# A change to a kernel

A Trainium2 kernel in Tile. Each change is traced through the code before it is run; then its result is given, and at the end why.

## The inputs

From the reference program:

~~~python
D_MODEL = 1024
BATCH = 1
SEQ = 1024
DEPTH = 2
N_A_LAYERS = DEPTH // 2
N_B_LAYERS = DEPTH - N_A_LAYERS
M_EXPAND = 2
M_D_INNER = M_EXPAND * D_MODEL
M_HEADDIM = 64
M_HEADS = M_D_INNER // M_HEADDIM
M_GROUPS = 4
M_D_STATE = 128
M_D_CONV = 4
M_CHUNK = 128
M_CONV_DIM = M_D_INNER + 2 * M_GROUPS * M_D_STATE
M_IN_DIM = 2 * M_D_INNER + 2 * M_GROUPS * M_D_STATE + M_HEADS
SB_HEAD_DIM = 64
SB_HEADS = D_MODEL // SB_HEAD_DIM
SB_WIDTH = SB_HEADS * SB_HEAD_DIM
SB_BLOCK = 128
EPS = 1e-6
kernel_name = 'yoco_mamba2_stickbreaking_adaln'
_drawn_inputs = setup_inputs
def setup_inputs(seed: int = 0) -> dict:
    key = jax.random.key(seed)
    ks = jax.random.split(key, 24)
    f32 = jnp.float32
    def nrm(k, shape, fan_in, mult=1.0):
        return jax.random.normal(k, shape, f32) * (mult * fan_in ** -0.5)
    def gain(k, shape):
        return 1.0 + 0.05 * jax.random.normal(k, shape, f32)
    def small(k, shape):
        return 0.01 * jax.random.normal(k, shape, f32)
    x = jax.random.normal(ks[0], (BATCH, SEQ, D_MODEL), f32)
    c = jax.random.normal(ks[1], (BATCH, D_MODEL), f32)
    ada_w = nrm(ks[2], (DEPTH, D_MODEL, 3 * D_MODEL), D_MODEL, 0.5)
    ada_b = small(ks[3], (DEPTH, 3 * D_MODEL))
    norm_g = gain(ks[4], (DEPTH, D_MODEL))
    m_in_w = nrm(ks[5], (N_A_LAYERS, D_MODEL, M_IN_DIM), D_MODEL)
    m_conv_w = nrm(ks[6], (N_A_LAYERS, M_D_CONV, M_CONV_DIM), M_D_CONV)
    m_conv_b = small(ks[7], (N_A_LAYERS, M_CONV_DIM))
    dt0 = jnp.exp(jax.random.uniform(ks[8], (N_A_LAYERS, M_HEADS), f32,
                                     np.log(1e-3).astype(np.float32), np.log(1e-1).astype(np.float32)))
    m_dt_bias = dt0 + jnp.log(-jnp.expm1(-dt0))
    m_a_log = jnp.log(jax.random.uniform(ks[9], (N_A_LAYERS, M_HEADS), f32, 1.0, 16.0))
    m_d = 1.0 + 0.1 * jax.random.normal(ks[10], (N_A_LAYERS, M_HEADS), f32)
    m_norm_g = gain(ks[11], (N_A_LAYERS, M_D_INNER))
    m_out_w = nrm(ks[12], (N_A_LAYERS, M_D_INNER, D_MODEL), M_D_INNER)
    kv_ada_w = nrm(ks[13], (D_MODEL, 2 * D_MODEL), D_MODEL, 0.5)
    kv_ada_b = small(ks[14], (2 * D_MODEL,))
    kv_norm_g = gain(ks[15], (D_MODEL,))
    kv_w = nrm(ks[16], (D_MODEL, 2 * SB_WIDTH), D_MODEL)
    sb_in_w = nrm(ks[17], (N_B_LAYERS, D_MODEL, 2 * SB_WIDTH), D_MODEL)
    sb_out_w = nrm(ks[18], (N_B_LAYERS, SB_WIDTH, D_MODEL), SB_WIDTH)
    final_g = gain(ks[19], (D_MODEL,))
    return {'x': x, 'c': c, 'ada_w': ada_w, 'ada_b': ada_b, 'norm_g': norm_g,
            'm_in_w': m_in_w, 'm_conv_w': m_conv_w, 'm_conv_b': m_conv_b,
            'm_dt_bias': m_dt_bias, 'm_a_log': m_a_log, 'm_d': m_d,
            'm_norm_g': m_norm_g, 'm_out_w': m_out_w,
            'kv_ada_w': kv_ada_w, 'kv_ada_b': kv_ada_b, 'kv_norm_g': kv_norm_g, 'kv_w': kv_w,
            'sb_in_w': sb_in_w, 'sb_out_w': sb_out_w, 'final_g': final_g}
def setup_inputs(seed=0):
    import zlib
    import numpy as np
    out = dict(_drawn_inputs(seed))
    spreads = {}
    factors = {'ada_b': 4.536,
     'm_conv_b': 8.0,
     'm_d': 2.99,
     'm_norm_g': 3.998,
     'kv_ada_b': 8.0,
     'kv_norm_g': 7.829}
    for name, (base, spread) in spreads.items():
        noise = np.random.default_rng([zlib.crc32(name.encode()), seed]).standard_normal(out[name].shape)
        drawn = base * np.exp(spread * noise) if base else spread * noise
        out[name] = __import__('jax').numpy.asarray(drawn.astype(out[name].dtype))
    for name, factor in factors.items():
        out[name] = (out[name] * factor).astype(out[name].dtype)
    return out
~~~

## The kernel

This version passes the check below. Parts that the changes do not touch are left out, as marked.

~~~python
from contextlib import ExitStack
import numpy as np
import concourse.bacc as _bacc
import concourse.bass as bass
import concourse.tile as _tile
from concourse import mybir
from concourse._compat import with_exitstack
from concourse.bass_utils import run_bass_kernel_spmd as _run
from concourse.masks import make_identity
F32 = mybir.dt.float32
F32R = mybir.dt.float32r
AF = mybir.ActivationFunctionType
ALU = mybir.AluOpType
PSUM = bass.MemoryType.PSUM
DRAM = bass.MemoryType.DRAM
P = 128
D = 1024
T = 1024
ND = D // P
NH = 2
HT = T // NH
DI = 2048
G = 4
HPG = 8
NC_ = T // P
CPH = HT // P
EPS = 1e-6
LAG = 3
AVD = 1
NPRE = 5
VEC = {}
_o = 0
for _n, _w in (("c", 8), ("b_sh0", 8), ("b_sc0", 8), ("b_ga0", 8), ("b_kvsh", 8), ("b_kvsc", 8),
               ("b_sh1", 8), ("b_sc1", 8), ("b_ga1", 8), ("g0", 8), ("g1", 8), ("gkv", 8),
               ("gfin", 8), ("gm", 16), ("cw", 96), ("cb", 24), ("dsk", 16), ("dtb", 32),
               ("alog", 32)):
    VEC[_n] = (_o, _w)
    _o += _w
NV = _o
def f(ap):
    return ap.bitcast(F32)
@with_exitstack
def tile_trunk(ctx, tc, xT, vec, ada0, adar, wxbc, wwave, wdt, wz, wmo, wk, wv, wq, wqz, wso, out,
               dbg=None):
    nc = tc.nc
    V, S, Q, E, Y = nc.vector, nc.scalar, nc.gpsimd, nc.tensor, nc.sync
    def pool(es, name, bufs=1, **kw):
        return es.enter_context(tc.tile_pool(name=name, bufs=bufs, reuse_waits="tile", **kw))
    const = pool(ctx, "const")
    ident = const.tile([P, P], F32, name="ident")
    make_identity(nc, ident)
    ones = const.tile([P, P], F32, name="ones")
    Q.memset(ones, 1.0)
    tri = const.tile([P, P], F32, name="tri")
    Q.affine_select(out=tri, in_=ones, pattern=[[1, P]], compare_op=ALU.is_ge, fill=0.0, base=0,
                    channel_multiplier=-1)
    epsb = const.tile([P, 1], F32, name="epsb")
    Q.memset(epsb, EPS)
    vt = const.tile([P, NV], F32, name="vt")
    Y.dma_start(out=vt, in_=vec)
    def vv(n, i=None, m=1):
        o, w = VEC[n]
        if i is None:
            return vt[:, o:o + w]
        return vt[:, o + i:o + i + m]
    xs_d = [tc.dram_tile([6, P, T], F32, name=f"xs_d{g}") for g in range(G)]
    ac_d = tc.dram_tile([NC_ * 32, P], F32, name="ac_d")
    ea_d = tc.dram_tile([NC_ * 32, P], F32, name="ea_d")
    ys_d = [[tc.dram_tile([4, P, HT], F32, name=f"ys_d{g}_{hf}") for hf in range(NH)] for g in range(G)]
    x1_d = [[tc.dram_tile([P, HT], F32, name=f"x1_d{d}_{hf}") for hf in range(NH)] for d in range(ND)]
    kd_d = [[tc.dram_tile([P, T], F32, name=f"kd_d{p}_{a}") for a in range(2)] for p in range(8)]
    kl_d = [tc.dram_tile([P, T], F32, name=f"kl_d{p}") for p in range(8)]
    vs_d = [tc.dram_tile([4, P, 8, 256], F32, name=f"vs_d{c}") for c in range(2)]
    gs_d = [[tc.dram_tile([P, HT], F32, name=f"gs_d{p}_{hf}") for hf in range(NH)] for p in range(8)]
    mod = const.tile([P, 8, 8], F32, name="mod")
    SH0, SC0, GA0, KSH, KSC, SH1, SC1, GA1 = range(8)
    cact = const.tile([P, 8], F32, name="cact")
    V.tensor_scalar(out=vv("b_sc0"), in0=vv("b_sc0"), scalar1=1.0, scalar2=None, op0=ALU.add)
    S.activation(cact, vv("c"), AF.Silu)
    tc.keep_in_program_order(S.preload_act_table_set("natural_log_exp_and_others"))
    act = pool(ctx, "act", bufs=32)
    pmm = pool(ctx, "pmm", bufs=2, space=PSUM)
    wp = {}
    def weight_pools(es, n, nr, nw):
        wp["r"] = pool(es, f"wraw{n}", bufs=nr)
        wp["h"] = pool(es, f"whp{n}", bufs=nw)
        wp["l"] = pool(es, f"wlp{n}", bufs=nw)
    esw = ctx.enter_context(ExitStack())
    weight_pools(esw, 0, 2, 2)
    esy = esw.enter_context(ExitStack())
    pdt = pool(esy, "pdtv")
    dtv, wdv, acv, eev, nac = [pdt.tile([P, NC_, 32], F32, name=n)
                               for n in ("dtv", "wdv", "acv", "eev", "nac")]
    def xi(m):
        return (m // 4, m % 4) if m < 16 else (m % 4, 4 + (m - 16) // 4)
    def act_tile(name):
        return act.tile([P, HT], F32R, tag="a", name=name)
    def mm_tile(name):
        return pmm.tile([P, HT], F32, tag="mm", name=name)
    def load_w(src, name, shape=(8, P), parts=1):
        r = wp["r"].tile([P, *shape], F32, tag="r", name="r" + name)
        Y.dma_start(out=r, in_=src)
        h = wp["h"].tile([P, *shape], F32R, tag="h", name="h" + name)
        l = wp["l"].tile([P, *shape], F32R, tag="l", name="l" + name)
        n = shape[0] // parts
        for i in range(0, shape[0], n):
            S.copy(h[:, i:i + n, :], r[:, i:i + n, :])
            V.tensor_tensor(out=l[:, i:i + n, :], in0=r[:, i:i + n, :], in1=f(h[:, i:i + n, :]),
                            op=ALU.subtract)
        return h, l
    def mm3(ps, wh, wl, xh, xl, first, last):
        E.matmul(ps, wh, xh, start=first, stop=False)
        E.matmul(ps, wh, xl, start=False, stop=False)
        E.matmul(ps, wl, xh, start=False, stop=last)
    def mm3r(ps, xh, xl, wh, wl, first, last):
        E.matmul(ps, xh, wh, start=first, stop=False)
        E.matmul(ps, xh, wl, start=False, stop=False)
        E.matmul(ps, xl, wh, start=False, stop=last)
    def inv_rms(ps, r, t, n):
        S.activation(r, ps, AF.Ln, bias=epsb, scale=1.0 / n)
        S.activation(r, r, AF.Exp, scale=-0.5)
        refine(ps, r, t, n)
    def refine(ps, r, t, n):
        V.scalar_tensor_tensor(out=t, in0=r, scalar=-0.5 / n, in1=r, op0=ALU.mult, op1=ALU.mult)
        V.scalar_tensor_tensor(out=t, in0=ps, scalar=n * EPS, in1=t, op0=ALU.add, op1=ALU.mult)
        V.scalar_tensor_tensor(out=r, in0=t, scalar=1.5, in1=r, op0=ALU.add, op1=ALU.mult)
    def modulate(tp, x, rb, s, b, hi, lo, name):
        hx = tp.tile([P, HT], F32, tag="hx", name="hx" + name)
        V.scalar_tensor_tensor(out=hx, in0=x, scalar=s, in1=rb, op0=ALU.mult, op1=ALU.mult)
        S.activation(hi, hx, AF.Identity, bias=b)
        V.scalar_tensor_tensor(out=lo, in0=hx, scalar=b, in1=f(hi), op0=ALU.add, op1=ALU.subtract)
    def store_dbg(name, ap_out, tile_):
        if dbg and name in dbg:
            Y.dma_start(out=ap_out(dbg[name]), in_=tile_)
    h0 = [[None] * NH for _ in range(ND)]
    with ExitStack() as es:
        pp = pool(es, "pp1", bufs=3, space=PSUM)
        es0 = es.enter_context(ExitStack())
        px = pool(es0, "px")
        tp = pool(es0, "tp1", bufs=2)
        pada = pool(es0, "pada0", bufs=2)
        ET = mybir.EngineType
        ms = es0.enter_context(ExitStack())
        ms.enter_context(tc.manual_schedule(engines={ET.PE, ET.Activation, ET.Pool}))
        xt = [[px.tile([P, HT], F32, name=f"x{d}_{hf}") for hf in range(NH)] for d in range(ND)]
        def load_x(hf):
            for d in range(ND):
                Y.dma_start(out=xt[d][hf], in_=xT[d, :, hf * HT:(hf + 1) * HT])
        load_x(0)
        NW = 3
        KP = 6
        a0s, wws = [], []
        for d in range(ND):
            a0 = pada.tile([P, 8, 256], F32, tag="a0", name=f"a0_{d}", bufs=4)
            Y.dma_start(out=a0, in_=ada0[d])
            ww = pada.tile([P, NW, P], F32, tag="ww", name=f"ww{d}", bufs=4)
            Y.dma_start(out=ww, in_=wwave[d])
            a0s.append(a0)
            wws.append(ww)
            if d == 0:
                load_x(1)
        rbs = [px.tile([P, HT], F32, name=f"rbx{hf}") for hf in range(NH)]
        pas, whl, accs = {}, {}, {}
        sps = [mm_tile(f"ssx{hf}") for hf in range(NH)]
        def square_sum(hf, ds):
            for d in ds:
                sq = [tp.tile([P, HT], F32, tag="sq", name=f"sq{d}_{hf}_{i}", bufs=6) for i in range(2)]
                for i in range(2):
                    S.activation(sq[i], xt[d + i][hf], AF.Square)
                V.tensor_tensor(out=sq[0], in0=sq[0], in1=sq[1], op=ALU.add)
                E.matmul(sps[hf], ones, sq[0], start=d == 0, stop=d == ND - 2)
        def gemv(d):
            a0 = a0s[d]
            acc = pada.tile([P, 256], F32, tag="acc0", name=f"acc0_{d}", bufs=3)
            accs[d] = acc
            V.tensor_scalar(out=acc, in0=a0[:, 0, :], scalar1=cact[:, 0:1], scalar2=None, op0=ALU.mult)
            for k in range(1, KP):
                V.scalar_tensor_tensor(out=acc, in0=a0[:, k, :], scalar=cact[:, k:k + 1], in1=acc,
                                       op0=ALU.mult, op1=ALU.add)
            for k in range(KP, 8):
                S.activation(a0[:, k, :], a0[:, k, :], AF.Identity, scale=cact[:, k:k + 1])
            Q.tensor_tensor(out=a0[:, KP, :], in0=a0[:, KP, :], in1=a0[:, 7, :], op=ALU.add)
            Q.tensor_tensor(out=acc, in0=a0[:, KP, :], in1=acc, op=ALU.add)
            wh = pada.tile([P, NW, P], F32R, tag="wwh", name=f"wwh{d}", bufs=4)
            wl = pada.tile([P, NW, P], F32R, tag="wwl", name=f"wwl{d}", bufs=4)
            S.copy(wh, wws[d])
            V.tensor_tensor(out=wl, in0=wws[d], in1=f(wh), op=ALU.subtract)
            whl[d] = wh, wl
        def columns(d):
            acc = accs.pop(d)
            pa = mm_tile(f"pa0_{d}")
            for i in range(2):
                E.matmul(pa[:, i:i + 1], acc[:, i * P:(i + 1) * P], ones[:, 0:1], start=True, stop=True)
            V.scalar_tensor_tensor(out=mod[:, SC0, d:d + 1], in0=pa[:, 1:2], scalar=vv("b_sc0", d),
                                   in1=vv("g0", d), op0=ALU.add, op1=ALU.mult)
            V.tensor_tensor(out=mod[:, SH0, d:d + 1], in0=pa[:, 0:1], in1=vv("b_sh0", d), op=ALU.add)
        def scaled(d, hf):
            Q.tensor_tensor(out=xt[d][hf], in0=xt[d][hf], in1=rbs[hf], op=ALU.mult)
        def modulate0(d, hf):
            hx = tp.tile([P, HT], F32, tag="hx", name=f"hx0_{d}_{hf}", bufs=3)
            S.activation(hx, xt[d][hf], AF.Identity, bias=mod[:, SH0, d:d + 1],
                         scale=mod[:, SC0, d:d + 1])
            hi, lo = h0[d][hf]
            S.copy(hi, hx)
            V.tensor_tensor(out=lo, in0=hx, in1=f(hi), op=ALU.subtract)
        for hf in range(NH):
            for d in range(ND):
                h0[d][hf] = (act_tile(f"h0h{d}_{hf}"), act_tile(f"h0l{d}_{hf}"))
        wave = [pp.tile([P, T], F32, tag="pr", name=f"prw{m}") for m in range(NW)]
        square_sum(0, (0, 2, 4, 6))
        inv_rms(sps[0], rbs[0], tp.tile([P, HT], F32, tag="rt", name="rt0"), D)
        gemv(0)
        scaled(0, 0)
        square_sum(1, (0, 2, 4, 6))
        columns(0)
        inv_rms(sps[1], rbs[1], tp.tile([P, HT], F32, tag="rt", name="rt1"), D)
        scaled(0, 1)
        gemv(1)
        for d in range(ND):
            for hf in range(NH):
                modulate0(d, hf)
                if d + 1 < ND:
                    scaled(d + 1, hf)
            if d + 2 < ND:
                gemv(d + 2)
            if 0 < d < ND - 1:
                columns(d + 1)
            for hf in range(NH):
                if d == 0 and hf == 1:
                    columns(1)
                for m in range(NW):
                    mm3(wave[m][:, hf * HT:(hf + 1) * HT], whl[d][0][:, m, :], whl[d][1][:, m, :],
                        *h0[d][hf], d == 0, d == ND - 1)
        ms.close()
        es0.close()
        px = pool(es, "pdt")
        pc = pool(es, "pc", bufs=3)
        pada = pool(es, "pada", bufs=2)
        def conv(m, ps):
            ac = pc.tile([P, T], F32, tag="cv", name=f"cv{m}")
            S.activation(ac, ps, AF.Identity, bias=vv("cb", m), scale=vv("cw", m * 4 + 3))
            for i in range(1, 4):
                V.scalar_tensor_tensor(out=ac[:, i:], in0=ps[:, :T - i], scalar=vv("cw", m * 4 + 3 - i),
                                       in1=ac[:, i:], op0=ALU.mult, op1=ALU.add)
            sv = pc.tile([P, T], F32, tag="sv", name=f"sv{m}")
            S.activation(sv, ac, AF.Silu)
            Y.dma_start(out=xs_d[xi(m)[0]][xi(m)[1]], in_=sv)
        def ada_rest(i):
            acc = pada.tile([P, D], F32, tag="acc", name=f"acc{i}")
            for k in range(8):
                r = pada.tile([P, D], F32, tag="ar", name=f"ar{i}_{k}", bufs=3)
                Y.dma_start(out=r, in_=adar[i, k])
                if k == 0:
                    V.tensor_scalar(out=acc, in0=r, scalar1=cact[:, 0:1], scalar2=None, op0=ALU.mult)
                else:
                    V.scalar_tensor_tensor(out=acc, in0=r, scalar=cact[:, k:k + 1], in1=acc,
                                           op0=ALU.mult, op1=ALU.add)
            pa = mm_tile(f"pa{i}")
            for d in range(ND):
                E.matmul(pa[:, d:d + 1], acc[:, d * P:(d + 1) * P], ones[:, 0:1], start=True, stop=True)
            bn, gn = ((GA0, "b_ga0", None), (KSH, "b_kvsh", None), (KSC, "b_kvsc", "gkv"),
                      (SH1, "b_sh1", None), (SC1, "b_sc1", "g1"), (GA1, "b_ga1", None))[i][1:]
            dst = mod[:, (GA0, KSH, KSC, SH1, SC1, GA1)[i], :]
            if gn is None:
                V.tensor_tensor(out=dst, in0=pa[:, 0:8], in1=vv(bn), op=ALU.add)
            else:
                V.scalar_tensor_tensor(out=dst, in0=pa[:, 0:8], scalar=1.0, in1=vv(bn), op0=ALU.add,
                                       op1=ALU.add)
                V.tensor_tensor(out=dst, in0=dst, in1=vv(gn), op=ALU.mult)
        def do_dt():
            raw = wp["r"].tile([P, 8, 32], F32, tag="r", name="rdt")
            Y.dma_start(out=raw, in_=wdt)
            wd = wp["h"].tile([P, 8, 64], F32R, tag="h", name="hdt")
            S.copy(wd[:, :, 0:32], raw)
            V.tensor_tensor(out=wd[:, :, 32:64], in0=raw, in1=f(wd[:, :, 0:32]), op=ALU.subtract)
            sb = px.tile([64, T], F32, tag="sq", name="dtsb")
            for hf in range(NH):
                ps = mm_tile(f"prdt{hf}")
                for k in range(ND):
                    E.matmul(ps[:64], wd[:, k, :], h0[k][hf][0], start=k == 0, stop=False)
                    E.matmul(ps[:64], wd[:, k, :], h0[k][hf][1], start=False, stop=k == ND - 1)
                S.copy(sb[:, hf * HT:(hf + 1) * HT], ps[:64])
            pt = mm_tile("ptdt")
            for c in range(NC_):
                E.transpose(pt[:, c * 64:(c + 1) * 64], sb[:, c * P:(c + 1) * P], ident[:64, :64])
            ptv = pt.rearrange("p (c k) -> p c k", k=64)
            sh = [P, NC_, 32]
            def tl(n):
                return px.tile(sh, F32, tag="dt" + n, name="dt" + n)
            u = tl("u")
            V.tensor_tensor(out=u, in0=ptv[:, :, 0:32],
                            in1=vv("dtb").unsqueeze(1).to_broadcast(sh), op=ALU.add)
            V.tensor_tensor(out=u, in0=ptv[:, :, 32:64], in1=u, op=ALU.add)
            e = tl("e")
            S.activation(e, u, AF.Abs)
            S.activation(e, e, AF.Exp, scale=-1.0)
            q = tl("q")
            V.tensor_scalar(out=q, in0=e, scalar1=2.0, scalar2=None, op0=ALU.add)
            V.reciprocal(out=q, in_=q)
            V.tensor_tensor(out=e, in0=e, in1=q, op=ALU.mult)
            z2 = tl("z2")
            V.tensor_tensor(out=z2, in0=e, in1=e, op=ALU.mult)
            V.tensor_scalar(out=q, in0=z2, scalar1=1.0 / 17, scalar2=None, op0=ALU.mult)
            for n in (15, 13, 11, 9, 7, 5, 3):
                V.scalar_tensor_tensor(out=q, in0=q, scalar=1.0 / n, in1=z2, op0=ALU.add, op1=ALU.mult)
            V.scalar_tensor_tensor(out=q, in0=q, scalar=1.0, in1=e, op0=ALU.add, op1=ALU.mult)
            V.tensor_scalar(out=u, in0=u, scalar1=0.0, scalar2=None, op0=ALU.max)
            V.scalar_tensor_tensor(out=dtv, in0=q, scalar=2.0, in1=u, op0=ALU.mult, op1=ALU.add)
            an = px.tile([P, 32], F32, name="an")
            S.activation(an, vv("alog"), AF.Exp)
            a = tl("a")
            V.scalar_tensor_tensor(out=a, in0=dtv, scalar=-1.0, in1=an.unsqueeze(1).to_broadcast(sh),
                                   op0=ALU.mult, op1=ALU.mult)
            pa = mm_tile("pacum")
            a2 = a.rearrange("p c h -> p (c h)")
            E.matmul(pa[:, 0:256], tri, a2, start=True, stop=True)
            E.matmul(pa[:, 256:512], ones, a2, start=True, stop=True)
            V.tensor_copy(acv.rearrange("p c h -> p (c h)"), pa[:, 0:256])
            V.tensor_tensor(out=a2, in0=pa[:, 256:512], in1=acv.rearrange("p c h -> p (c h)"),
                            op=ALU.subtract)
            S.activation(eev.rearrange("p c h -> p (c h)"), pa[:, 256:512], AF.Exp)
            S.activation(a, a, AF.Exp)
            V.tensor_tensor(out=wdv, in0=a, in1=dtv, op=ALU.mult)
            V.tensor_scalar(out=nac, in0=acv, scalar1=-1.0, scalar2=None, op0=ALU.mult)
            pt2 = mm_tile("ptac")
            act2 = px.tile([P, 2, P], F32, name="act2")
            eat2 = px.tile([P, 2, P], F32, name="eat2")
# ... lines 328 to 340 left out
        for m in range(NW):
            raw = pc.tile([P, T], F32, tag="rw", name=f"rw{m}", bufs=2)
            S.copy(raw, wave[m])
            conv(m, raw)
        for n, m in enumerate(todo):
            wh, wl = ws.pop(m) if m in ws else load_w(wxbc[m], f"x{m}")
            ps = pp.tile([P, T], F32, tag="pr", name=f"pr{m}")
# ... lines 348 to 357 left out
        Y.dma_start(out=dbg["dt"], in_=dtv)
        Y.dma_start(out=dbg["ac"], in_=acv)
        Y.dma_start(out=dbg["wd"], in_=wdv)
        Y.dma_start(out=dbg["mod"], in_=mod)
# ... lines 362 to 365 left out
    with ExitStack() as es:
# ... lines 367 to 371 left out
        ppt = pool(es, "p2t", space=PSUM)
        def zproj(g, hf, j, dst):
            wh, wl = load_w(wz[4 * g + j], f"z{g}_{hf}_{j}")
            ps = mm_tile(f"pz{g}_{hf}_{j}")
            for k in range(ND):
                mm3(ps, wh[:, k, :], wl[:, k, :], *h0[k][hf], k == 0, k == ND - 1)
                if k == ND - 1:
                    S.copy(dst, ps)
                yield
        def load_g(g, hf):
            n = f"{g}_{hf}"
            hs = slice(hf * HT, (hf + 1) * HT)
            xg = pw.tile([P, 4, HT], F32, tag="xg", name="xg" + n)
            Y.dma_start(out=xg, in_=xs_d[g][0:4, :, hs].rearrange("j p t -> p j t"))
            bt = pq.tile([P, HT], F32, tag="bt", name="bt" + n)
            Y.dma_start(out=bt, in_=xs_d[g][4, :, hs])
            ct = pq.tile([P, HT], F32, tag="ct", name="ct" + n)
            Y.dma_start(out=ct, in_=xs_d[g][5, :, hs])
            sz = pw.tile([P, 4, HT], F32, tag="sz", name="sz" + n)
            y = pw.tile([P, 4, HT], F32, tag="y", name="y" + n)
            return dict(g=g, hf=hf, xg=xg, bt=bt, ct=ct, sz=sz, y=y)
        st = [pst.tile([P, 512], F32, name=f"st{g}") for g in range(G)]
        def chunk_a(u, c):
# ... lines 395 to 401 left out
            lm = pq.tile(sh3, F32, tag="lm", name="lm" + n, bufs=3)
            Y.dma_start(out=lm, in_=ac_d[r0:r0 + 8, :].rearrange("h t -> (h t)").partition_broadcast(P)
                        .rearrange("p (h t) -> p h t", t=P))
            eb = pq.tile([P, 4, P], F32, tag="eb", name="eb" + n)
# ... lines 406 to 412 left out
            px = ppt.tile([P, 512], F32, tag="px", name="px" + n)
            for j in range(4):
                E.transpose(px[:, j * P:(j + 1) * P], xg[:, j, cs], ident)
            pb = ppt.tile([P, 2 * P], F32, tag="pb", name="pb" + n)
# ... lines 417 to 419 left out
            xd = pq.tile([P, HPG, 64], F32, tag="xd", name="xd" + n)
# ... lines 421 to 423 left out
            if c < NC_ - 1:
                xw = pq.tile([P, HPG, 64], F32, tag="xw", name="xw" + n)
                V.tensor_tensor(out=xw, in0=px3, op=ALU.mult,
                                in1=wdv[:, c, hsl].unsqueeze(2).to_broadcast([P, HPG, 64]))
                bs = pq.tile([P, P], F32, tag="bs", name="bs" + n)
# ... lines 429 to 431 left out
        def chunk_b(u, c, xd, xw, bs, lm, eb):
# ... lines 433 to 437 left out
            if c < NC_ - 1:
                ps = ppt.tile([P, 512], F32, tag="ps", name="ps" + n)
                E.matmul(ps, bs, xw.rearrange("p h k -> p (h k)"), start=True, stop=True)
            if c > 0:
                yo = ppt.tile([P, 4, P], F32, tag="yo", name="yo" + n)
# ... lines 443 to 453 left out
            yd = ppt.tile([P, 4, P], F32, tag="yd", name="yd" + n)
# ... lines 455 to 461 left out
        def gate(u, last):
# ... lines 463 to 467 left out
            sq = pw.tile([P, HT], F32, tag="sq", name=f"sq{n}", bufs=1)
            for j in range(4):
# ... lines 470 to 474 left out
                else:
                    sj = pw.tile([P, HT], F32, tag="sq2", name=f"sq{n}_{j}")
# ... lines 477 to 479 left out
        def norm_store(u, sq):
            g, hf, y = u["g"], u["hf"], u["y"]
            n = f"{g}_{hf}"
            hs = slice(hf * HT, (hf + 1) * HT)
            ps = ppt.tile([P, HT], F32, tag="rs", name="rs" + n)
            E.matmul(ps, ones, sq, start=True, stop=True)
            r = pw.tile([P, HT], F32, tag="rb", name="rb" + n, bufs=1)
            inv_rms(ps, r, pw.tile([P, HT], F32, tag="sq2", name="rt" + n), 512)
            for j in range(4):
                V.scalar_tensor_tensor(out=y[:, j, :], in0=y[:, j, :], scalar=vv("gm", 4 * g + j), in1=r,
                                       op0=ALU.mult, op1=ALU.mult)
                Y.dma_start(out=ys_d[g][hf][j], in_=y[:, j, :])
# ... lines 492 to 531 left out
    with ExitStack() as es:
        px1 = pool(es, "px1")
        tp = pool(es, "tp3", bufs=2)
        bact = pool(es, "bact", bufs=16)
        pp = pool(es, "pp3", space=PSUM)
        def b_tile(name):
            return bact.tile([P, HT], F32R, tag="b", name=name)
        def load_y(hf):
# ... lines 540 to 544 left out
            for k in range(16):
                hi, lo = yy[k]
                r = pyr.tile([P, HT], F32, tag="yr", name=f"yr{k}_{hf}")
# ... lines 548 to 556 left out
        for hf in range(NH):
            hs = slice(hf * HT, (hf + 1) * HT)
            yy = ynext
            sqs = pxa.tile([P, HT], F32, tag="sqs", name=f"sqs1_{hf}")
            for d in range(ND):
                xr = (pxa if hf == 0 and d < 2 else px1).tile([P, HT], F32, name=f"x1_{d}_{hf}")
# ... lines 563 to 574 left out
                else:
                    sq = tp.tile([P, HT], F32, tag="hx", name=f"sq1_{d}_{hf}")
# ... lines 577 to 580 left out
            ps = pp.tile([P, HT], F32, tag="ss", name=f"ss1_{hf}")
            E.matmul(ps, ones, sqs, start=True, stop=True)
            rb[hf] = px1.tile([P, HT], F32, name=f"rb1_{hf}")
            inv_rms(ps, rb[hf], tp.tile([P, HT], F32, tag="hx", name=f"rt1_{hf}"), D)
# ... lines 585 to 595 left out
        for hf in range(NH):
            hs = slice(hf * HT, (hf + 1) * HT)
            for m in range(8):
# ... lines 599 to 602 left out
                kh = tp.tile([P, HT], F32R, tag="kh", name=f"kh{m}_{hf}")
                kl = tp.tile([P, HT], F32R, tag="kl", name=f"kl{m}_{hf}")
# ... lines 605 to 610 left out
            for ch in range(2):
                ps = [pp.tile([P, 512], F32, tag=f"v{s}", name=f"pv{s}_{ch}_{hf}") for s in range(4)]
# ... lines 613 to 620 left out
                for s in range(4):
                    vt_ = tp.tile([P, 4, 256], F32R, tag="vs", name=f"vs{s}_{ch}_{hf}")
# ... lines 623 to 647 left out
    def split_g(hf, k, g):
        hi, lo = act_tile(f"gh{k}_{hf}"), act_tile(f"gl{k}_{hf}")
        S.copy(hi, g)
        V.tensor_tensor(out=lo, in0=g, in1=f(hi), op=ALU.subtract)
        gg[hf][k] = hi, lo
    def load_gs(hf, k):
        r = pg.tile([P, HT], F32, tag="gr", name=f"gr{k}_{hf}")
        Y.dma_start(out=r, in_=gs_d[k][hf])
        split_g(hf, k, r)
    with ExitStack() as es:
        pa = pool(es, "p5", bufs=2)
        pp = pool(es, "pp5", bufs=2, space=PSUM)
        def qproj(p):
            wh, wl = load_w(wq[p], f"q{p}", parts=4)
            qa = pa.tile([P, T], F32R, tag="qa", name=f"qa{p}")
            qb = pa.tile([P, T], F32R, tag="qb", name=f"qb{p}")
# ... lines 664 to 677 left out
        def zproj1(p):
            wh, wl = load_w(wqz[p], f"qz{p}", parts=4)
            szs[p] = [None] * NH
            for hf in range(NH):
                sz = pa.tile([P, HT], F32, tag="sz", name=f"qsz{p}_{hf}")
# ... lines 683 to 690 left out
        def oproj(d):
            if d < NPRE:
                t = pg.tile([P, HT], F32, tag="x2", name=f"x2_{d}", bufs=NPRE)
# ... lines 694 to 704 left out
        def load_head(p, a):
            kd = pa.tile([P, T], F32R, tag="kd", name=f"kd{p}_{a}")
            Y.dma_start(out=f(kd), in_=kd_d[p][a])
            vv_ = pa.tile([P, 8, P], F32R, tag="vv", name=f"vv{p}_{a}")
            Y.dma_start(out=f(vv_), in_=vs_d[p // 4][p % 4, :, :, a * P:(a + 1) * P])
            return kd, vv_
        def load_kl(p):
            kl = pa.tile([P, T], F32R, tag="klt", name=f"klt{p}")
            Y.dma_start(out=f(kl), in_=kl_d[p])
            return kl
        def scores(p, a, i):
# ... lines 716 to 721 left out
            kp = pa.tile([P, T + 1], F32, tag="kp", name="kp" + n, bufs=LAG + 1)
            be = pa.tile([P, T], F32, tag="be", name="be" + n, bufs=LAG + 1)
            for c0 in range(0, w, HT):
                c1 = min(w, c0 + HT)
                ps = pp.tile([P, HT], F32, tag="sc", name=f"sc{n}_{c0}", bufs=2)
# ... lines 727 to 740 left out
        def transposes(p, a, i, be, ah, al):
            n = f"{p}_{a}_{i}"
            tc_ = slice((i % 2) * P, (i % 2 + 1) * P)
            for b0 in range(0, i + 1, 4):
                m = min(4, i + 1 - b0)
                ps = pp.tile([P, 4, P], F32, tag="at", name=f"at{n}_{b0}", bufs=3)
                for j in range(m):
                    E.transpose(ps[:, j, :], be[:, (b0 + j) * P:(b0 + j + 1) * P], ident)
                hi, lo = ah[b0 // 4][:, 0:m, tc_], al[b0 // 4][:, 0:m, tc_]
                S.copy(hi, ps[:, 0:m, :])
                V.tensor_tensor(out=lo, in0=ps[:, 0:m, :], in1=f(hi), op=ALU.subtract)
        def av(p, a, t, ah, al):
            n = f"{p}_{a}_{t}"
            vv_, g = heads[p, a][1], gs[p]
            ps = pp.tile([P, 256], F32, tag="av", name="av" + n, bufs=1)
# ... lines 756 to 763 left out
            tmp = pa.tile([P, 256], F32, tag="ot", name="ot" + n)
# ... lines 765 to 774 left out
        es.enter_context(tc.manual_schedule(engines={mybir.EngineType.PE}))
        qs, szs, heads, kls, gs = {}, {}, {}, {}, {}
        for _ in qproj(0):
# ... lines 778 to 780 left out
        def filler():
            for p in range(8):
                if p < 7:
                    yield from qproj(p + 1)
                yield from zproj1(p)
            for k in range(7):
                load_gs(1, k)
            for d in range(NPRE + 1):
                yield from oproj(d)
        fl = filler()
        for _ in range(8):
# ... lines 792 to 795 left out
        for n in range(len(steps) + LAG + AVD):
# ... lines 797 to 799 left out
            if 0 <= m < len(steps):
                p, a, i = steps[m]
                t = i // 2
                if i % 2 == 0:
                    rows[p, a, t] = [[pa.tile([P, 4, 256], F32R, tag=tg, name=f"{tg}{p}_{a}_{t}_{b}", bufs=3)
# ... lines 805 to 812 left out
            if n < len(steps):
                p, a, i = steps[n]
                if n % 8 == 0:
                    if a == 0:
                        gs[p] = pa.tile([P, T], F32, tag="g", name=f"g{p}", bufs=1)
# ... lines 818 to 825 left out
        for _ in fl:
# ... lines 827 to 833 left out
    with ExitStack() as es:
# ... lines 835 to 838 left out
        def keep_w(d):
            r = pf.tile([P, 8, P], F32, tag="wr", name=f"rs{d}")
            Y.dma_start(out=r, in_=wso[d])
            h = pw.tile([P, 8, P], F32R, name=f"hs{d}")
            l = pw.tile([P, 8, P], F32R, name=f"ls{d}")
            S.copy(h, r)
            V.tensor_tensor(out=l, in0=r, in1=f(h), op=ALU.subtract)
            wos[d] = h, l
        def finish(hf, c0, c1, ds, x2, r):
            for d, t in zip(ds, x2):
                V.scalar_tensor_tensor(out=t, in0=t, scalar=vv("gfin", d), in1=r, op0=ALU.mult,
                                       op1=ALU.mult)
                Y.dma_start(out=out[d, :, hf * HT + c0:hf * HT + c1], in_=t)
                yield
# ... lines 853 to 856 left out
        for hf, c0, c1, ds in ((1, 0, 512, (0, 5, 1, 2, 3, 4, 6, 7)), (0, 0, 256, (6, 7, 0, 1, 2, 3, 4, 5)),
# ... lines 858 to 862 left out
            sqs = pf.tile(sh, F32, tag="sqs", name="sqs2_" + n)
            pss = pp.tile([P, HT], F32, tag="ss", name="ss2_" + n)[:, 0:w]
            x2 = []
            if hf == 0:
                x2t = pf.tile([P, 8, w], F32, tag="x2q", name="x2_" + n)
            for i, d in enumerate(ds):
# ... lines 869 to 872 left out
                else:
                    t = pf.tile(sh, F32, tag=f"x2_{d}", name=f"x2_{d}", bufs=1)
# ... lines 875 to 878 left out
                elif hf == 1:
                    ps = mm_tile(f"ps{d}_{n}")
                else:
                    ps = pp.tile([P, HT], F32, tag="pq", name=f"ps{d}_{n}", bufs=4)[:, 0:w]
                if hf == 1 and d < NPRE:
                    mm3(ps, w7[0][:, d, :], w7[1][:, d, :], *gg[1][7], True, True)
                elif hf == 1 and d == NPRE:
                    mm3(ps, part[d][1][:, 7, :], part[d][2][:, 7, :], *gg[1][7], False, True)
                else:
                    if d not in wos:
                        keep_w(d)
                    wh, wl = wos[d]
                    for k in range(ND):
                        h, l = gg[hf][k]
                        mm3(ps, wh[:, k, :], wl[:, k, :], h[:, c0:c1], l[:, c0:c1], k == 0, k == ND - 1)
                V.scalar_tensor_tensor(out=t, in0=ps, scalar=mod[:, GA1, d:d + 1], in1=t, op0=ALU.mult,
                                       op1=ALU.add)
                x2.append(t)
                if i == 0:
                    S.activation(sqs, t, AF.Square)
                else:
                    sq = pf.tile(sh, F32, tag="sq", name=f"sq2_{d}_{n}")
# ... lines 901 to 903 left out
                if last:
                    S.activation(t, t, AF.Identity, scale=vv("gfin", d))
                if hf == 1 and d == 4:
                    tc.keep_in_program_order(S.preload_act_table_set("natural_log_exp_and_others"))
                    for k in range(7):
                        load_gs(0, k)
                next(done, None)
            E.matmul(pss, ones, sqs, start=True, stop=False)
            E.matmul(pss, ones, sq, start=False, stop=True)
            r = pf.tile(sh, F32, tag="rb", name="rb2_" + n)
            inv_rms(pss, r, pf.tile(sh, F32, tag="sq", name="rt2_" + n), D)
# ... lines 915 to 921 left out
def _col_tiles(w):
    k, m = w.shape
    return np.ascontiguousarray(w.reshape(k // P, P, m // P, P).transpose(2, 1, 0, 3))
def layout(x, c, ada_w, ada_b, norm_g, m_in_w, m_conv_w, m_conv_b, m_dt_bias, m_a_log, m_d,
           m_norm_g, m_out_w, kv_ada_w, kv_ada_b, kv_norm_g, kv_w, sb_in_w, sb_out_w, final_g):
    con = np.ascontiguousarray
    def cols(v):
        return v.reshape(-1, P).T
    a = {}
    a["xT"] = con(x[0].T).reshape(ND, P, T)
    w_in = m_in_w[0]
    w_xbc = _col_tiles(w_in[:, DI:DI + 3072])
    cw = m_conv_w[0].reshape(4, 24, P).transpose(2, 1, 0).reshape(P, 96)
    dsk = np.repeat(m_d[0].reshape(16, 2).T, 64, axis=0)
    vec = np.zeros((P, NV), np.float32)
    for n, v in (("c", cols(c[0])),
                 ("b_sh0", cols(ada_b[0, :D])), ("b_sc0", cols(ada_b[0, D:2 * D])),
                 ("b_ga0", cols(ada_b[0, 2 * D:])),
                 ("b_kvsh", cols(kv_ada_b[:D])), ("b_kvsc", cols(kv_ada_b[D:])),
                 ("b_sh1", cols(ada_b[1, :D])), ("b_sc1", cols(ada_b[1, D:2 * D])),
                 ("b_ga1", cols(ada_b[1, 2 * D:])),
                 ("g0", cols(norm_g[0])), ("g1", cols(norm_g[1])), ("gkv", cols(kv_norm_g)),
                 ("gfin", cols(final_g)), ("gm", cols(m_norm_g[0])), ("cw", cw),
                 ("cb", cols(m_conv_b[0])), ("dsk", dsk),
                 ("dtb", np.broadcast_to(m_dt_bias[0], (P, 32))),
                 ("alog", np.broadcast_to(m_a_log[0], (P, 32)))):
        o, w = VEC[n]
        vec[:, o:o + w] = v
    a["vec"] = vec
    a["ada0"] = con(ada_w[0, :, :2 * D].reshape(8, P, 2, ND, P).transpose(3, 1, 0, 2, 4)
                    ).reshape(ND, P, 8, 256)
    a["adar"] = con(np.stack([ada_w[0, :, 2 * D:], kv_ada_w[:, :D], kv_ada_w[:, D:],
                              ada_w[1, :, :D], ada_w[1, :, D:2 * D], ada_w[1, :, 2 * D:]])
                    ).reshape(6, 8, P, D)
    a["wxbc"] = w_xbc
    a["wwave"] = con(w_xbc[:3].transpose(2, 1, 0, 3))
    a["wdt"] = con(w_in[:, 5120:].reshape(8, P, 32).transpose(1, 0, 2))
    a["wz"] = _col_tiles(w_in[:, :DI])
    a["wmo"] = con(_col_tiles(m_out_w[0]).reshape(8, P, 2, 8, P).transpose(2, 0, 1, 3, 4))
    a["wk"] = _col_tiles(kv_w[:, :D])
    a["wv"] = con(kv_w[:, D:].reshape(4, 2, P, 2, 512).transpose(3, 0, 2, 1, 4))
    a["wq"] = _col_tiles(sb_in_w[0][:, :D])
    a["wqz"] = _col_tiles(sb_in_w[0][:, D:])
    a["wso"] = _col_tiles(sb_out_w[0])
    return a
ORDER = ["xT", "vec", "ada0", "adar", "wxbc", "wwave", "wdt", "wz", "wmo", "wk", "wv", "wq", "wqz",
         "wso"]
def kernel(**inputs):
    arrays = layout(**{k: np.asarray(v) for k, v in inputs.items()})
    nc = _bacc.Bacc("TRN2", target_bir_lowering=False, num_devices=1)
    args = [nc.dram_tensor(n, arrays[n].shape, mybir.dt.from_np(arrays[n].dtype),
                           kind="ExternalInput").ap() for n in ORDER]
    out = nc.dram_tensor("out", (ND, P, T), F32, kind="ExternalOutput").ap()
    with _tile.TileContext(nc, schedule_with_timeline_sim=True) as tc:
        tile_trunk(tc, *args, out)
    r = _run(nc, [arrays], core_ids=[0])
    o = np.asarray(r.results[0]["out"]).reshape(D, T)
    return np.ascontiguousarray(o.T)[None]
~~~

## The check

Each version is built for the chip and then run in the instruction-level simulator with its race detector on. The run must end, and the outputs must be finite and agree with the reference within bounds. A version can fail by a data race, a semaphore race, a deadlock, NaN or inf, wrong values, a read of memory that it has not written, or a refusal by the build. The simulator fills memory that was never written with NaN and refuses most reads of bytes that still belong to an earlier tile. Tile gives a tile its slot at its first write; tiles of one tag take their slots in the order in which the code first writes them, while other ready work may be reordered; a deadlock over slots is found when the kernel is built.

## Change 1, to the kernel above

~~~diff
--- before.py
+++ after.py
@@ -30,7 +30,7 @@
 NPRE = 5
 VEC = {}
 _o = 0
-for _n, _w in (("c", 8), ("b_sh0", 8), ("b_sc0", 8), ("b_ga0", 8), ("b_kvsh", 8), ("b_kvsc", 8),
+for _n, _w in (("b_sh0", 8), ("b_sc0", 8), ("b_ga0", 8), ("b_kvsh", 8), ("b_kvsc", 8),
                ("b_sh1", 8), ("b_sc1", 8), ("b_ga1", 8), ("g0", 8), ("g1", 8), ("gkv", 8),
                ("gfin", 8), ("gm", 16), ("cw", 96), ("cb", 24), ("dsk", 16), ("dtb", 32),
                ("alog", 32)):
@@ -40,7 +40,7 @@
 def f(ap):
     return ap.bitcast(F32)
 @with_exitstack
-def tile_trunk(ctx, tc, xT, vec, ada0, adar, wxbc, wwave, wdt, wz, wmo, wk, wv, wq, wqz, wso, out,
+def tile_trunk(ctx, tc, xT, c, vec, ada0, adar, wxbc, wwave, wdt, wz, wmo, wk, wv, wq, wqz, wso, out,
                dbg=None):
     nc = tc.nc
     V, S, Q, E, Y = nc.vector, nc.scalar, nc.gpsimd, nc.tensor, nc.sync
@@ -57,12 +57,12 @@
     epsb = const.tile([P, 1], F32, name="epsb")
     Q.memset(epsb, EPS)
     vt = const.tile([P, NV], F32, name="vt")
-    Y.dma_start(out=vt, in_=vec)
     def vv(n, i=None, m=1):
         o, w = VEC[n]
         if i is None:
             return vt[:, o:o + w]
         return vt[:, o + i:o + i + m]
+    c_d = tc.dram_tile([8, P], F32, name="c_d")
     xs_d = [tc.dram_tile([6, P, T], F32, name=f"xs_d{g}") for g in range(G)]
     ac_d = tc.dram_tile([NC_ * 32, P], F32, name="ac_d")
     ea_d = tc.dram_tile([NC_ * 32, P], F32, name="ea_d")
@@ -74,10 +74,12 @@
     gs_d = [[tc.dram_tile([P, HT], F32, name=f"gs_d{p}_{hf}") for hf in range(NH)] for p in range(8)]
     mod = const.tile([P, 8, 8], F32, name="mod")
     SH0, SC0, GA0, KSH, KSC, SH1, SC1, GA1 = range(8)
-    cact = const.tile([P, 8], F32, name="cact")
-    V.tensor_scalar(out=vv("b_sc0"), in0=vv("b_sc0"), scalar1=1.0, scalar2=None, op0=ALU.add)
-    S.activation(cact, vv("c"), AF.Silu)
+    c8 = const.tile([8, P], F32, name="c8")
+    Y.dma_start(out=c8, in_=c)
+    S.activation(c8, c8, AF.Silu)
     tc.keep_in_program_order(S.preload_act_table_set("natural_log_exp_and_others"))
+    V.scalar_tensor_tensor(out=vv("b_sc0"), in0=vv("b_sc0"), scalar=1.0, in1=vv("g0"), op0=ALU.add,
+                           op1=ALU.mult)
     act = pool(ctx, "act", bufs=32)
     pmm = pool(ctx, "pmm", bufs=2, space=PSUM)
     wp = {}
@@ -135,6 +137,7 @@
     h0 = [[None] * NH for _ in range(ND)]
     with ExitStack() as es:
         pp = pool(es, "pp1", bufs=3, space=PSUM)
+        crow = pool(es, "pcr").tile([P, D], F32, name="crow")
         es0 = es.enter_context(ExitStack())
         px = pool(es0, "px")
         tp = pool(es0, "tp1", bufs=2)
@@ -143,24 +146,25 @@
         ms = es0.enter_context(ExitStack())
         ms.enter_context(tc.manual_schedule(engines={ET.PE, ET.Activation, ET.Pool}))
         xt = [[px.tile([P, HT], F32, name=f"x{d}_{hf}") for hf in range(NH)] for d in range(ND)]
-        def load_x(hf):
+        for hf in range(NH):
             for d in range(ND):
                 Y.dma_start(out=xt[d][hf], in_=xT[d, :, hf * HT:(hf + 1) * HT])
-        load_x(0)
+                if hf == 0 and d == 3:
+                    Y.dma_start(out=c_d, in_=c8)
+            if hf == 0:
+                Y.dma_start(out=crow, in_=c_d.rearrange("j p -> (j p)").partition_broadcast(P))
+                Y.dma_start(out=vt, in_=vec)
         NW = 3
-        KP = 6
         a0s, wws = [], []
         for d in range(ND):
-            a0 = pada.tile([P, 8, 256], F32, tag="a0", name=f"a0_{d}", bufs=4)
+            a0 = pada.tile([P, 2, D], F32, tag="a0", name=f"a0_{d}", bufs=4)
             Y.dma_start(out=a0, in_=ada0[d])
-            ww = pada.tile([P, NW, P], F32, tag="ww", name=f"ww{d}", bufs=4)
+            ww = pada.tile([P, NW, P], F32, tag="ww", name=f"ww{d}", bufs=3)
             Y.dma_start(out=ww, in_=wwave[d])
             a0s.append(a0)
             wws.append(ww)
-            if d == 0:
-                load_x(1)
         rbs = [px.tile([P, HT], F32, name=f"rbx{hf}") for hf in range(NH)]
-        pas, whl, accs = {}, {}, {}
+        whl = {}
         sps = [mm_tile(f"ssx{hf}") for hf in range(NH)]
         def square_sum(hf, ds):
             for d in ds:
@@ -170,30 +174,18 @@
                 V.tensor_tensor(out=sq[0], in0=sq[0], in1=sq[1], op=ALU.add)
                 E.matmul(sps[hf], ones, sq[0], start=d == 0, stop=d == ND - 2)
         def gemv(d):
-            a0 = a0s[d]
-            acc = pada.tile([P, 256], F32, tag="acc0", name=f"acc0_{d}", bufs=3)
-            accs[d] = acc
-            V.tensor_scalar(out=acc, in0=a0[:, 0, :], scalar1=cact[:, 0:1], scalar2=None, op0=ALU.mult)
-            for k in range(1, KP):
-                V.scalar_tensor_tensor(out=acc, in0=a0[:, k, :], scalar=cact[:, k:k + 1], in1=acc,
-                                       op0=ALU.mult, op1=ALU.add)
-            for k in range(KP, 8):
-                S.activation(a0[:, k, :], a0[:, k, :], AF.Identity, scale=cact[:, k:k + 1])
-            Q.tensor_tensor(out=a0[:, KP, :], in0=a0[:, KP, :], in1=a0[:, 7, :], op=ALU.add)
-            Q.tensor_tensor(out=acc, in0=a0[:, KP, :], in1=acc, op=ALU.add)
+            for i, m in enumerate((SH0, SC0)):
+                a = a0s[d][:, i, :]
+                V.scalar_tensor_tensor(out=a, in0=a, scalar=1.0, in1=crow, op0=ALU.mult, op1=ALU.mult,
+                                       accum_out=mod[:, m, d:d + 1])
             wh = pada.tile([P, NW, P], F32R, tag="wwh", name=f"wwh{d}", bufs=4)
             wl = pada.tile([P, NW, P], F32R, tag="wwl", name=f"wwl{d}", bufs=4)
             S.copy(wh, wws[d])
-            V.tensor_tensor(out=wl, in0=wws[d], in1=f(wh), op=ALU.subtract)
+            (Q if d > 1 else V).tensor_tensor(out=wl, in0=wws[d], in1=f(wh), op=ALU.subtract)
             whl[d] = wh, wl
-        def columns(d):
-            acc = accs.pop(d)
-            pa = mm_tile(f"pa0_{d}")
-            for i in range(2):
-                E.matmul(pa[:, i:i + 1], acc[:, i * P:(i + 1) * P], ones[:, 0:1], start=True, stop=True)
-            V.scalar_tensor_tensor(out=mod[:, SC0, d:d + 1], in0=pa[:, 1:2], scalar=vv("b_sc0", d),
-                                   in1=vv("g0", d), op0=ALU.add, op1=ALU.mult)
-            V.tensor_tensor(out=mod[:, SH0, d:d + 1], in0=pa[:, 0:1], in1=vv("b_sh0", d), op=ALU.add)
+            S.activation(mod[:, SC0, d:d + 1], mod[:, SC0, d:d + 1], AF.Identity, scale=vv("g0", d),
+                         bias=vv("b_sc0", d))
+            S.activation(mod[:, SH0, d:d + 1], mod[:, SH0, d:d + 1], AF.Identity, bias=vv("b_sh0", d))
         def scaled(d, hf):
             Q.tensor_tensor(out=xt[d][hf], in0=xt[d][hf], in1=rbs[hf], op=ALU.mult)
         def modulate0(d, hf):
@@ -208,12 +200,12 @@
                 h0[d][hf] = (act_tile(f"h0h{d}_{hf}"), act_tile(f"h0l{d}_{hf}"))
         wave = [pp.tile([P, T], F32, tag="pr", name=f"prw{m}") for m in range(NW)]
         square_sum(0, (0, 2, 4, 6))
+        square_sum(1, (0, 2))
         inv_rms(sps[0], rbs[0], tp.tile([P, HT], F32, tag="rt", name="rt0"), D)
+        square_sum(1, (4, 6))
+        scaled(0, 0)
+        inv_rms(sps[1], rbs[1], tp.tile([P, HT], F32, tag="rt", name="rt1"), D)
         gemv(0)
-        scaled(0, 0)
-        square_sum(1, (0, 2, 4, 6))
-        columns(0)
-        inv_rms(sps[1], rbs[1], tp.tile([P, HT], F32, tag="rt", name="rt1"), D)
         scaled(0, 1)
         gemv(1)
         for d in range(ND):
@@ -223,11 +215,7 @@
                     scaled(d + 1, hf)
             if d + 2 < ND:
                 gemv(d + 2)
-            if 0 < d < ND - 1:
-                columns(d + 1)
             for hf in range(NH):
-                if d == 0 and hf == 1:
-                    columns(1)
                 for m in range(NW):
                     mm3(wave[m][:, hf * HT:(hf + 1) * HT], whl[d][0][:, m, :], whl[d][1][:, m, :],
                         *h0[d][hf], d == 0, d == ND - 1)
@@ -246,25 +234,18 @@
             S.activation(sv, ac, AF.Silu)
             Y.dma_start(out=xs_d[xi(m)[0]][xi(m)[1]], in_=sv)
         def ada_rest(i):
-            acc = pada.tile([P, D], F32, tag="acc", name=f"acc{i}")
-            for k in range(8):
-                r = pada.tile([P, D], F32, tag="ar", name=f"ar{i}_{k}", bufs=3)
-                Y.dma_start(out=r, in_=adar[i, k])
-                if k == 0:
-                    V.tensor_scalar(out=acc, in0=r, scalar1=cact[:, 0:1], scalar2=None, op0=ALU.mult)
-                else:
-                    V.scalar_tensor_tensor(out=acc, in0=r, scalar=cact[:, k:k + 1], in1=acc,
-                                           op0=ALU.mult, op1=ALU.add)
-            pa = mm_tile(f"pa{i}")
+            dst = mod[:, (GA0, KSH, KSC, SH1, SC1, GA1)[i], :]
             for d in range(ND):
-                E.matmul(pa[:, d:d + 1], acc[:, d * P:(d + 1) * P], ones[:, 0:1], start=True, stop=True)
+                r = pada.tile([P, D], F32, tag="ar", name=f"ar{i}_{d}", bufs=3)
+                Y.dma_start(out=r, in_=adar[i, d])
+                V.scalar_tensor_tensor(out=r, in0=r, scalar=1.0, in1=crow, op0=ALU.mult, op1=ALU.mult,
+                                       accum_out=dst[:, d:d + 1])
             bn, gn = ((GA0, "b_ga0", None), (KSH, "b_kvsh", None), (KSC, "b_kvsc", "gkv"),
                       (SH1, "b_sh1", None), (SC1, "b_sc1", "g1"), (GA1, "b_ga1", None))[i][1:]
-            dst = mod[:, (GA0, KSH, KSC, SH1, SC1, GA1)[i], :]
             if gn is None:
-                V.tensor_tensor(out=dst, in0=pa[:, 0:8], in1=vv(bn), op=ALU.add)
+                V.tensor_tensor(out=dst, in0=dst, in1=vv(bn), op=ALU.add)
             else:
-                V.scalar_tensor_tensor(out=dst, in0=pa[:, 0:8], scalar=1.0, in1=vv(bn), op0=ALU.add,
+                V.scalar_tensor_tensor(out=dst, in0=dst, scalar=1.0, in1=vv(bn), op0=ALU.add,
                                        op1=ALU.add)
                 V.tensor_tensor(out=dst, in0=dst, in1=vv(gn), op=ALU.mult)
         def do_dt():
@@ -934,8 +915,7 @@
     cw = m_conv_w[0].reshape(4, 24, P).transpose(2, 1, 0).reshape(P, 96)
     dsk = np.repeat(m_d[0].reshape(16, 2).T, 64, axis=0)
     vec = np.zeros((P, NV), np.float32)
-    for n, v in (("c", cols(c[0])),
-                 ("b_sh0", cols(ada_b[0, :D])), ("b_sc0", cols(ada_b[0, D:2 * D])),
+    for n, v in (("b_sh0", cols(ada_b[0, :D])), ("b_sc0", cols(ada_b[0, D:2 * D])),
                  ("b_ga0", cols(ada_b[0, 2 * D:])),
                  ("b_kvsh", cols(kv_ada_b[:D])), ("b_kvsc", cols(kv_ada_b[D:])),
                  ("b_sh1", cols(ada_b[1, :D])), ("b_sc1", cols(ada_b[1, D:2 * D])),
@@ -948,11 +928,11 @@
         o, w = VEC[n]
         vec[:, o:o + w] = v
     a["vec"] = vec
-    a["ada0"] = con(ada_w[0, :, :2 * D].reshape(8, P, 2, ND, P).transpose(3, 1, 0, 2, 4)
-                    ).reshape(ND, P, 8, 256)
-    a["adar"] = con(np.stack([ada_w[0, :, 2 * D:], kv_ada_w[:, :D], kv_ada_w[:, D:],
-                              ada_w[1, :, :D], ada_w[1, :, D:2 * D], ada_w[1, :, 2 * D:]])
-                    ).reshape(6, 8, P, D)
+    a["c"] = c.reshape(8, P)
+    a["ada0"] = con(ada_w[0, :, :2 * D].T.reshape(2, ND, P, D).transpose(1, 2, 0, 3))
+    a["adar"] = con(np.stack([ada_w[0, :, 2 * D:].T, kv_ada_w[:, :D].T, kv_ada_w[:, D:].T,
+                              ada_w[1, :, :D].T, ada_w[1, :, D:2 * D].T, ada_w[1, :, 2 * D:].T])
+                    ).reshape(6, ND, P, D)
     a["wxbc"] = w_xbc
     a["wwave"] = con(w_xbc[:3].transpose(2, 1, 0, 3))
     a["wdt"] = con(w_in[:, 5120:].reshape(8, P, 32).transpose(1, 0, 2))
@@ -964,7 +944,7 @@
     a["wqz"] = _col_tiles(sb_in_w[0][:, D:])
     a["wso"] = _col_tiles(sb_out_w[0])
     return a
-ORDER = ["xT", "vec", "ada0", "adar", "wxbc", "wwave", "wdt", "wz", "wmo", "wk", "wv", "wq", "wqz",
+ORDER = ["xT", "c", "vec", "ada0", "adar", "wxbc", "wwave", "wdt", "wz", "wmo", "wk", "wv", "wq", "wqz",
          "wso"]
 def kernel(**inputs):
     arrays = layout(**{k: np.asarray(v) for k, v in inputs.items()})
~~~

### Trace

1. The diff in order, without judgement.
- `VEC` loses `("c", 8)`, so NV shrinks by 8 and every later offset moves down by 8; `b_sh0` is now at 0 and `b_sc0` at 8.
- `tile_trunk` takes a new argument `c`.
- `Y.dma_start(out=vt, in_=vec)` is removed beside the `vt` tile; a DRAM tile `c_d` [8, P] is added.
- `cact` is replaced by `c8` [8, P], loaded from `c` and put through Silu in place. The in-place update of `vv("b_sc0")` becomes `(b_sc0 + 1) * g0`.
- `crow` [P, D] gets a pool of its own inside the first `es`.
- The x loads become one loop with stores and loads of `c_d`, `crow` and `vt` placed among them.
- `a0` becomes [P, 2, D] with 4 buffers; `ww` goes from 4 buffers to 3.
- `gemv` becomes two dot products with `accum_out` into `mod`, and two ACTIVATEs finish `mod`; `columns`, its matmuls and `acc0` go.
- The prologue calls are reordered.
- `ada_rest` uses `accum_out` per d, without PSUM.
- `layout` and `ORDER` follow.

2. Offsets. Do the host and the kernel still agree after `"c"` leaves `VEC`? Both read `VEC[n]`; `layout` drops the `("c", cols(c[0]))` entry, and `vv("c")` had one reader, the removed Silu line. `ORDER` puts `"c"` second, which matches `xT, c, vec`. `a["c"] = c.reshape(8, P)` turns 1024 values into [8, 128]. Agreement holds.

3. The `c` path. `Y.dma_start(out=c8, in_=c)` writes all 8 x 128 values, then Silu runs in place over them. In the load loop, at hf = 0 and d = 3, `Y.dma_start(out=c_d, in_=c8)` stores them, and after d = 7 `crow` is loaded from `c_d` broadcast to 128 partitions. Could the load read `c_d` before the store lands? The Trainium skill's page on DMA says that two DMAs on one queue are not ordered by it. Here both accesses name the tile `c_d`, and a dependency is traced between write and read, so the load waits on the store's semaphore. Element j*128 + p of `crow` is silu(c) at that index.

4. Who writes `vt` before its first read? The old top-level line is gone. The remaining writer from the host is `Y.dma_start(out=vt, in_=vec)` in the loop `for hf in range(NH)`, inside the later `with ExitStack() as es`. Code before it that reads `vt`:
`V.scalar_tensor_tensor(out=vv("b_sc0"), in0=vv("b_sc0"), scalar=1.0, in1=vv("g0"), op0=ALU.add, op1=ALU.mult)`.
It stands right after `preload_act_table_set`, ahead of `act = pool(ctx, "act", bufs=32)`, so it is traced first. It reads columns 8 to 15 (`b_sc0`) and, with nine 8-wide entries before it, `g0` from column 64 to 71. No earlier instruction writes any byte of `vt`.

5. Can scheduling save it by running the DMA earlier? Dependencies follow traced order. The vector instruction reads and writes `vt`; the DMA writes the same columns later, so the traced edges are write-after-read and write-after-write: the DMA must wait for the vector instruction. VectorE being outside `manual_schedule` does not lift those edges. On every schedule the read comes before the data.

6. The consequence. The const pool has one buffer per tag, and `vt` gets its slot at its first write, which is this same instruction. Its inputs are bytes nobody wrote, filled with NaN by the simulator. After that, the DMA replaces all of `vt` with raw `vec`, so columns 8 to 15 hold plain `b_sc0`, never `(1 + b_sc0) * g0`.

7. What that does downstream, if the read were let through. In `gemv`, `S.activation(mod[:, SC0, d:d + 1], ..., scale=vv("g0", d), bias=vv("b_sc0", d))` gives dot * g0 + b_sc0 where dot * g0 + (1 + b_sc0) * g0 is wanted. With g0 near 1 and `ada_b` small, the modulation scale lacks roughly 1. That would be finite but wrong, a second fault of the same misplacement, met later.

8. `gemv` itself. `ada0` transposed to (2048, 1024), reshaped (2, 8, 128, 1024) and transposed (1, 2, 0, 3) is [8, 128, 2, 1024], as `a0` [P, 2, D] expects. Each row p of `a0s[d][:, i, :]` is one output column's weights, so its product with `crow`, summed, is the wanted dot product. The add of `b_sh0` follows on ScalarE, reading `mod` after the traced accumulator write. Nothing to add here.

9. Slots. `a0` stays at 8192 bytes times 4. `ww3` reuses `ww0`'s slot, whose readers are `S.copy(wh, wws[0])` and the subtract in `gemv(0)`; neither needs `ww3`, so no cycle appears for d = 0, and d = 4 with `ww7` has the same form. `sq` has 6 buffers and each pass takes 2; `square_sum(1, (0, 2))` before `inv_rms(sps[0], ...)` needs only x and free `sq` tiles. `sps` takes both `mm` slots, and with `columns` gone no other `mm` tile is asked for in this phase. PSUM is 3 x 2 + 2 = 8 banks as before.

10. Space, briefly: `crow` adds 4096 bytes, while `acc0` (3 x 1024) and one `ww` (1536) leave that phase; in the next, `acc` (2 x 4096) leaves. `c8` adds 512 and `cact` drops out. Growth is small.

11. `ada_rest`. For i = 0, d = 0 to 7 fills `dst[:, d:d + 1]` from `adar[i, d]`, [P, D] with outputs on partitions, then the bias is added; KSC and SC1 keep the 1.0 and the gain. `crow` lives in a pool of the outer `es`, so closing `es0` leaves it valid. This place holds.

12. Weighing. The early vector read of `vt` is certain and is among the first vector instructions executed, ahead of the wrong SC0 values. The expected failure is a read of never-written memory; a NaN report from that instruction, or wrong values later, are lesser readings of the same fault. The forecast is that the version fails with the unwritten read.

Verdict before the run: it reads memory that it has not written, or goes out of bounds (chance of passing: 2 in 100).

### Result

The version read memory that it had not written, or went out of bounds.

~~~text
RuntimeError: Attempt to read data for sbuf tensor vt_69 (id: 10) accessed memory that's uninitialized
~~~

## Why change 1 failed

Another version passed the same check. Against the failing version:

~~~diff
--- before.py
+++ after.py
@@ -78,8 +78,6 @@
     Y.dma_start(out=c8, in_=c)
     S.activation(c8, c8, AF.Silu)
     tc.keep_in_program_order(S.preload_act_table_set("natural_log_exp_and_others"))
-    V.scalar_tensor_tensor(out=vv("b_sc0"), in0=vv("b_sc0"), scalar=1.0, in1=vv("g0"), op0=ALU.add,
-                           op1=ALU.mult)
     act = pool(ctx, "act", bufs=32)
     pmm = pool(ctx, "pmm", bufs=2, space=PSUM)
     wp = {}
@@ -154,6 +152,8 @@
             if hf == 0:
                 Y.dma_start(out=crow, in_=c_d.rearrange("j p -> (j p)").partition_broadcast(P))
                 Y.dma_start(out=vt, in_=vec)
+                V.scalar_tensor_tensor(out=vv("b_sc0"), in0=vv("b_sc0"), scalar=1.0, in1=vv("g0"),
+                                       op0=ALU.add, op1=ALU.mult)
         NW = 3
         a0s, wws = [], []
         for d in range(ND):
~~~

The change removes `Y.dma_start(out=vt, in_=vec)` from beside the tile and reissues it inside `for hf in range(NH)`, after the `crow` load. The update `V.scalar_tensor_tensor(out=vv("b_sc0"), in0=vv("b_sc0"), scalar=1.0, in1=vv("g0"), ...)` still stands before `act = pool(ctx, "act", bufs=32)`. It reads columns 8 to 15 and 64 to 71 of `vt`, which nothing has written, and the message names `vt_69` as uninitialized. The deciding rule comes from the code and the language's dependency tracking: edges follow traced order, so the later load waits for this instruction instead of feeding it. The simulator's refusal of unwritten bytes is the checker's rule and what the message reports.

The repair deletes the early instruction and places it directly after the `vt` load. It then has a true read-after-write edge on that load, which cures the fault rather than silencing the check.

A chip would be harmed too, by the code (not run): the update would compute from stale bytes, then the load would overwrite it with plain `b_sc0`. `bias=vv("b_sc0", d)` would then give `dot * g0 + b_sc0` instead of `dot * g0 + (1 + b_sc0) * g0`, so the modulation scale would lack roughly 1.

The trace in hindsight. The forecast was right, by the real cause: step 4 found the read ahead of any writer, and step 5 showed that no reordering can put the load first. Step 4's words "with nine 8-wide entries before it" are false: eight entries, `b_sh0` to `b_ga1`, precede `g0`, and 8 x 8 = 64 gives the stated columns 64 to 71. The other recounted numbers hold, among them 8192 bytes per `a0`, 4096 for `crow` and 3 x 2 + 2 = 8 PSUM banks. Step 7's second fault, the update overwritten by the load, is absent from the passing version, since the moved instruction follows the load. The pass of that version also fits the closures of steps 3 and 8 to 11 in the simulator.

To carry over. When a change moves the load of a shared constant tile later, list every instruction that uses any slice of it and check that each is traced after the load's new place, in-place updates included, because an update left ahead both reads unwritten bytes and is overwritten by the load.
